# A change to a kernel

A Trainium2 kernel in raw Bass. Each change is traced through the code before it is run; then its result is given, and at the end why.

## The inputs

From the reference program:

~~~python
D_MODEL = 1024
BATCH = 1
SEQ = 512
DEPTH = 1
CHUNK = 64
N_MEM = 256
HEAD_DIM = 64
D_MIX = D_MODEL
FOX_HEADS = D_MIX // 2 // HEAD_DIM
CHK_HEADS = D_MIX // 2 // HEAD_DIM
D_FOX = FOX_HEADS * HEAD_DIM
D_CHK = CHK_HEADS * HEAD_DIM
LEFT_CHUNKS = 8
BAND = (LEFT_CHUNKS + 1) * CHUNK
MAX_REL = 128
N_REL = 2 * MAX_REL + 1
Q_BLOCK = 128
MEM_HEADS = 4
MEM_HEAD_DIM = D_MODEL // MEM_HEADS
D_FF = 4 * D_MODEL
EPS = 1e-6
D_IN = 3 * D_FOX + FOX_HEADS + 3 * D_CHK
D_MIX_2 = D_MODEL
ATT_HEADS = 8
ATT_KV_HEADS = 2
ATT_HEAD_DIM = 64
WINDOW = 128
ATT_BLOCK = 128
GLA_HEADS = 4
GLA_DK = 64
GLA_DV = 128
GLA_GATE_RANK = 16
GLA_TAU = 16.0
GLA_CHUNK = 64
PEER_HEADS = 8
PEER_QDIM = 256
N_KEYS = 128
N_EXPERTS = N_KEYS * N_KEYS
PEER_TOPK = 16
PEER_BLOCK = 128
NORM_EPS = 1e-6
ATT_Q_W = ATT_HEADS * ATT_HEAD_DIM
ATT_KV_W = ATT_KV_HEADS * ATT_HEAD_DIM
GLA_QK_W = GLA_HEADS * GLA_DK
GLA_V_W = GLA_HEADS * GLA_DV
IN_WIDTH = sum(IN_SIZES)
_drawn_inputs = setup_inputs
def setup_inputs(seed=0):
    out = dict(first_inputs(seed))
    for name, value in second_inputs(seed + 1).items():
        if name != "x":
            out[name + "_2"] = value
    return out
def setup_inputs(seed=0):
    import zlib
    import numpy as np
    out = dict(_drawn_inputs(seed))
    spreads = {}
    factors = {'b_ada_2': 6.126,
     'norm1_w_2': 8.0,
     'attn_sinks_2': 8.0,
     'gla_gate_bias_2': 8.0,
     'gla_norm_w_2': 8.0,
     'norm2_w_2': 8.0,
     'peer_wq_2': 7.655,
     'peer_subkeys_2': 7.643,
     'peer_u_2': 8.0,
     'peer_v_2': 7.606,
     'final_norm_w_2': 2.736}
    for name, (base, spread) in spreads.items():
        noise = np.random.default_rng([zlib.crc32(name.encode()), seed]).standard_normal(out[name].shape)
        drawn = base * np.exp(spread * noise) if base else spread * noise
        out[name] = __import__('jax').numpy.asarray(drawn.astype(out[name].dtype))
    for name, factor in factors.items():
        out[name] = (out[name] * factor).astype(out[name].dtype)
    return out
~~~

## The kernel

This version passes the check below. Parts that the changes do not touch are left out, as marked.

~~~python
import math
from contextlib import ExitStack
import numpy as np
import concourse.bass as bass
from concourse import mybir
F32 = mybir.dt.float32
F32R = mybir.dt.float32r
BF16 = mybir.dt.bfloat16
U32 = mybir.dt.uint32
ALU = mybir.AluOpType
ACT = mybir.ActivationFunctionType
AX = mybir.AxisListType
P = 128
TOK = 512
NB = TOK // P
D = 1024
KT = D // P
COLS = 512
HALF = 256
EPS = 1e-6
NEG = -1e30
HEADS = 8
HD = 64
SPAN = 64
MAX_REL = 128
REL_W = TOK + P - 1
MEM = 256
MB = MEM // P
MEM_HEADS = 4
MEM_HD = D // MEM_HEADS
FF_T = 4 * D // P // 2
SWA_HEADS = 8
# ... lines 33 to 37 left out
FADE_SWA, FADE_DVE = 5, 6
# ... lines 39 to 46 left out
RING = 8
# ... lines 48 to 52 left out
W_SLOTS = 3
# ... lines 54 to 57 left out
C_ROUND, G_ROUND = 16, FF_T + 2 * NB
C_CHK, G_CHK = C_IN + 6, G_IN + 12
C_GV, C_AQ, C_GLR, C_AKV, C_GQ, C_GG = (C_IN2 + i for i in (0, 2, 4, 5, 6, 8))
G_GV, G_AQ, G_GLR, G_AK, G_AV, G_GQ, G_GG = (G_IN2 + i for i in (0, 4, 8, 9, 10, 14, 18))
# ... lines 62 to 70 left out
SCALED = [N_MIX, N_Y, N_MEMPRE, N_MEMY, N_FF, N_ATT2]
# ... lines 72 to 86 stand in the diff
        def sb(name, shape, dt=F32):
            return ctx.enter_context(nc.sbuf_tensor(name, shape, dt))
        def sem(name):
            return ctx.enter_context(nc.semaphore(name))
        pair = [ctx.enter_context(nc.psum_tensor(f"bank{2 * i}_{2 * i + 1}", [P, 2 * COLS], F32)) for i in range(4)]
        bank = [pair[i // 2][:, i % 2 * COLS:(i % 2 + 1) * COLS] for i in range(8)]
        X = sb("x_res", [P, NB, D])
        XN = sb("x_norm", [P, NB, D])
        def below(*shapes):
            with ExitStack() as inner:
                return [inner.enter_context(nc.sbuf_tensor(name, shape, dt)) for name, shape, dt in shapes]
        HTH, = below(("h_T_high", [P, KT, TOK], F32R))
        HT = sb("h_T", [P, KT, TOK])
        HTL, = below(("h_T_low", [P, KT, TOK], F32R))
        GATE = sb("gate_rows", [P, 2, D])
# ... lines 102 to 104 left out
        W = sb("weights", [P, W_SLOTS, KT * COLS])
        _, WFL, WFH = below(("mixer_parts", [P, 14848], F32), ("w_forget_low", [P, KT * 72], F32R),
                            ("w_forget_high", [P, KT * 72], F32R))
        FHH, FHL = below(("hidden_high", [P, FF_T, TOK], F32R), ("hidden_low", [P, FF_T, TOK], F32R))
        AREA = sb("area", [P, 16384])
        SCR = sb("scratch", [P, 4096])
        GROW = sb("gain_row", [P, D])
        NWROW = sb("gla_norm_row", [P, COLS])
        ident = sb("ident", [P, P])
        identb = sb("ident_bf", [P, P], BF16)
        ones = sb("ones", [P, P])
        epsc = sb("eps_col", [P, 1])
        onesb = sb("ones_bf", [P, COLS], BF16)
        winb = sb("window_mask", [P, 2 * P], BF16)
        headsel = sb("head_select", [P, HEADS])
        gcol = sb("gain_cols", [P, 7, KT])
        bfcol = sb("forget_bias", [P, 1])
        gbcol = sb("gate_bias", [P, 2])
        bada = sb("b_ada_cols", [P, 48])
        mod = sb("mod_cols", [P, 48])
# ... lines 125 to 134 stand in the diff
        prstd = sb("post_rstd", [P, 3, NB])
        ssy = sb("gla_sum_sq", [P, NB, GLA_HEADS])
        rsy = sb("gla_rstd", [P, NB, GLA_HEADS])
        def area(lo, n, **dims):
            v = AREA[:, lo:lo + n]
            return v.rearrange("p (a b) -> p a b", **dims) if dims else v
        fqT, fkT, cqT, ckT = (area(2048 * i, 2048, b=TOK) for i in range(4))
        wf = area(14848, KT * 72)
# ... lines 143 to 150 stand in the diff
        aqT, akT, av = area(0, 2048, b=TOK), area(2048, 512), area(2560, 512, b=P)
# ... lines 152 to 162 left out
        def query_T(b, i):
# ... lines 164 to 166 left out
                return pqT12[:, i, b - 1, :]
# ... lines 168 to 177 stand in the diff
            return G_CHK <= g < G_CHK + 12 or G_GQ <= g < G_OUT2
# ... lines 179 to 199 left out
        def scr(lo, n, dt=None, **dims):
# ... lines 201 to 238 left out
        proj_done, proj_out = sem("proj_done"), sem("proj_out")
# ... lines 240 to 242 left out
        head_ready, sc_done, mx_ready, p_ready = map(sem, ("head_ready", "sc_done", "mx_ready", "p_ready"))
        pt_done, pt_ready, pv_done, y_done = map(sem, ("pt_done", "pt_ready", "pv_done", "y_done"))
# ... lines 245 to 258 left out
        act_step, dve_step, pool_step = sem("act_step"), sem("dve_step"), sem("pool_step")
        block = ctx.enter_context(nc.Block())
        def columns(name, first, step=1):
# ... lines 262 to 289 left out
        def _(sp):
# ... lines 291 to 298 left out
            sp.dma_start(sinks[:], A["sinks"].partition_broadcast(P)).then_inc(consts_landed, 16)
            rows = 0
            for c in range(C_END):
# ... lines 302 to 307 left out
                sp.dma_start(to, chunks[c]).then_inc(w_landed[c % W_SLOTS], 16)
# ... lines 309 to 315 left out
                if c == C_IN + 5:
                    sp.dma_start(GROW[:], A["gain_rows"][0].partition_broadcast(P)).then_inc(rows_landed, 16)
# ... lines 318 to 331 stand in the diff
                    sp.dma_start(GROW[:], A["gain_rows"][1].partition_broadcast(P)).then_inc(row1_landed, 16)
# ... lines 333 to 357 left out
        def _(pool):
            steps = [0]
            def link(ins):
                steps[0] += 1
                ins.then_inc(pool_step, 1)
                pool.wait_ge(pool_step, steps[0])
            def split(c):
                raw, high, low = split_parts(c)
                pool.wait_ge(w_landed[c % W_SLOTS], 16 * (c // W_SLOTS + 1))
                link(pool.tensor_copy(high, raw))
                pool.tensor_tensor(low, raw, high.bitcast(F32), ALU.subtract).then_inc(w_split, 1)
# ... lines 369 to 407 left out
            def keys(l):
# ... lines 409 to 411 left out
                to, raw, fades = (level_half(t, l, 0) for t in (gk2[:, l % 2], gkT, fade[l]))
                if l < 2:
                    ins = pool.tensor_tensor(gk2[:, l], gkT, fade[l], ALU.mult)
                else:
                    ins = pool.tensor_tensor(to, raw, fades, ALU.mult)
# ... lines 417 to 423 stand in the diff
                k, turn = r % RING, turn_of(b, r)
# ... lines 425 to 430 left out
                if turn > 0:
                    pool.wait_ge(u_free[k], turn)
                index = bass.IndirectOffsetOnAxis(ap=expert[:, b % 2, r:r + 1], axis=0)
                pool.indirect_dma_start(up_slot(b, r), None, A["peer_u"], index).then_inc(u_landed[k], 16)
            def down_row(b, r):
# ... lines 436 to 438 left out
                if turn > 0:
                    pool.wait_ge(v_free[k], turn)
# ... lines 441 to 448 left out
        def _(act):
            steps = [0]
            def link(ins):
                steps[0] += 1
                ins.then_inc(act_step, 1)
                act.wait_ge(act_step, steps[0])
# ... lines 455 to 498 left out
            def evac_post(s, first, following):
                for half in range(2):
                    for b in range(NB):
# ... lines 502 to 513 left out
                        if half == 1:
                            act.wait_ge(proj_out, g + 1)
                            link(act.activation(t, t, ACT.Identity, bias=psq[:, s, b, 0:1]))
                            act.activation(t, t, ACT.Sqrt, scale=1.0 / D, bias=epsc[:]).then_inc(post_ready, 1)
# ... lines 518 to 527 left out
                if following == N_ATT2:
# ... lines 529 to 532 left out
                    turned(N_ATT2, 2, scol[:, 0, :], mod[:, 0:8])
# ... lines 534 to 559 stand in the diff
            act.wait_ge(consts_landed, 112)
            transposed(N_MIX, gcol[:, GC_MIX, :])
            for j in range(4):
                evac(G_IN + j, fqT[:, j, :], scale=HD ** -0.5)
# ... lines 564 to 567 left out
            link(act.activation(fe, fe, ACT.Exp, scale=-1.0))
            act.activation(fe, fe, ACT.Ln, bias=1.0).then_inc(f_log, 1)
            for j in range(4):
# ... lines 571 to 590 stand in the diff
                                   accum_out=ssq[:, i:i + 1]).then_inc(mem_squared, 1)
            def squares_y(b, half):
                i = STATS[N_Y][half] + b
                ins = act.activation(HT[:, 2 * b + half, :], XN[:, b, half * COLS:(half + 1) * COLS], ACT.Square,
                                     accum_out=ssq[:, i:i + 1])
# ... lines 596 to 602 stand in the diff
            for i in range(NB):
                root(STATS[N_Y][0] + i, D // 2)
            for k in range(KT):
# ... lines 606 to 612 stand in the diff
                evac(G_MK[j], mkT[:, j, :], width=MEM)
# ... lines 614 to 620 left out
            for j in range(4, 8):
                evac(G_MK[j], mkT[:, j, :], width=MEM)
            for n in range(2):
                for b in range(MB):
                    evac(G_MV + MB * n + b, mv[:, b, n * COLS:(n + 1) * COLS])
# ... lines 626 to 632 stand in the diff
            act.activation(crow, crow, ACT.Silu).then_inc(c_ready, 1)
            for r in range(2):
# ... lines 635 to 639 left out
                if r == 0:
                    for i in range(2 * NB):
                        act.wait_ge(proj_done, G_FF2 + i + 1)
                        act.copy(XN[:, i % NB, (i // NB) * COLS:(i // NB + 1) * COLS], bank[i][:]).then_inc(proj_out, 1)
# ... lines 644 to 655 left out
            act.activation(fade[0], fade[0], ACT.Ln, bias=1.0).then_inc(z_log, 1)
            for b in range(NB):
                evac(G_AV + b, av[:, b, :], width=P, lo=P)
            def faded(l):
                if l < FADE_DVE:
                    act.wait_ge(fade_in, l + 1)
                    link(act.activation(fade[l], fade[l], ACT.Abs))
                else:
                    m = GLA_HALVES[l]
                    if l == 8:
                        act.wait_ge(gq_ready, 3)
                        act.wait_ge(gk_ready, 3)
                    for j in range(2):
                        for lo in range(0, TOK, 2 * m):
                            ins = act.activation(fade[l][:, j, lo:lo + 2 * m], decay[:, j, lo:lo + 2 * m], ACT.Abs, scale=-1.0,
# ... lines 671 to 691 stand in the diff
                    act.copy(GATE[:, i, half * COLS:(half + 1) * COLS], bank[6 + half][:]).then_inc(gate_ready, 1)
            def quadrants(l, b):
# ... lines 694 to 696 left out
                src = level_scores(NB * l + b)
                to = attd[:, b, :].rearrange("p (i t) -> p i t", i=GLA_HEADS)
# ... lines 699 to 701 left out
            def cross(i):
                act.wait_ge(ga_done, NB * 8 + i + 1)
                act.copy(atto[:, i, :].rearrange("p (i c) -> p i c", i=GLA_HEADS), cross_scores(i)).then_inc(ga_out, 1)
# ... lines 705 to 851 left out
        def _(pe):
# ... lines 853 to 902 left out
            def plain_tok(c, x, b, ps):
                pe.wait_ge(w_landed[c % W_SLOTS], 16 * (c // W_SLOTS + 1))
                for k in range(KT):
                    ins = pe.matmul(ps, x[:, k, b * P:(b + 1) * P], W[:, c % W_SLOTS, k * COLS:(k + 1) * COLS],
# ... lines 907 to 973 stand in the diff
            transposes(N_MIX, XN, NB)
# ... lines 975 to 978 left out
                            k == 0, k == KT - 1)
# ... lines 980 to 997 stand in the diff
            def memory_keys(lo, hi):
                for j in range(lo, hi):
                    w, ps = plain_half(C_MK[j // 2]), begin(G_MK[j])[:, 0:MEM]
                    for k in range(KT):
                        if j == 0:
                            pe.wait_ge(ht_ready, KT * N_MEM + k + 1)
# ... lines 1004 to 1010 stand in the diff
            pe.wait_ge(xn_ready, BLOCKS[N_Y] + 4)
            transposes(N_Y, XN, NB)
# ... lines 1013 to 1028 left out
            pe.wait_ge(xn_ready, BLOCKS[N_MEMPRE] + 4)
# ... lines 1030 to 1037 stand in the diff
                tiles_tok(C_MO + 2 * n, G_MO + NB * n, h, NB, by_block=(n == 1))
# ... lines 1039 to 1105 left out
            pe.wait_ge(proj_out, G_GLR + 1)
            for j in range(2):
                pe.matmul(bank[4 + j][:], up[:, j * P:(j + 1) * P], glrT, start=True, stop=True).then_inc(z_done, 1)
            for b in range(NB):
                w, ps = arrived(C_AKV), begin(G_AV + b)
                for k in range(KT):
                    ins = three(ps[:, 0:HALF], [t[:, k, b * P:(b + 1) * P] for t in h], [t[:, k * HALF:(k + 1) * HALF] for t in w],
# ... lines 1113 to 1126 stand in the diff
            def gate_row(i):
# ... lines 1128 to 1133 left out
            def level_free(n):
# ... lines 1135 to 1137 left out
                elif l < MASKED_DVE:
                    pe.wait_ge(ga_masked, (l - 1) * NB + b + 1)
# ... lines 1140 to 1146 stand in the diff
                    kk, qq = gkT, gqT
# ... lines 1148 to 1206 left out
                def turn(n, rows, first=False, last=False):
                    done = summed.index((b, rows[0]))
                    for i, r in enumerate(rows):
                        pe.wait_ge(wdiag_ready, n * len(rows) + (done + i + 1))
                        pe.wait_ge(v_landed[r % RING], n * 16 + 16 * (turn_of(b, r) + 1))
                        for half in range(2):
                            ins = pe.matmul(bank[half][:], wdiag[:, (done + i) % 4, :], vring[r % RING][:, half * COLS:(half + 1) * COLS],
                                            start=(first and i == 0), stop=(last and i == len(rows) - 1))
                        ins.then_inc(v_free[r % RING], 1)
# ... lines 1216 to 1290 left out
        def _(dve):
            steps = [0]
            def link(ins):
                steps[0] += 1
                ins.then_inc(dve_step, 1)
                dve.wait_ge(dve_step, steps[0])
# ... lines 1297 to 1306 left out
            def split(*cs):
                for c in cs:
                    raw, high, low = split_parts(c)
                    dve.wait_ge(w_landed[c % W_SLOTS], 16 * (c // W_SLOTS + 1))
                    link(dve.tensor_copy(high, raw))
                    dve.tensor_tensor(low, raw, high.bitcast(F32), ALU.subtract).then_inc(w_split_v, 1)
# ... lines 1313 to 1345 left out
            def add_post(s, landed, value, following):
                dve.wait_ge(landed, value)
                for b in range(NB):
# ... lines 1349 to 1357 left out
                    dve.tensor_tensor(X[:, b, :], X[:, b, :], XN[:, b, :], ALU.add).then_inc(x_ready, 1)
# ... lines 1359 to 1368 left out
                reciprocal_root(following, NB - 1)
# ... lines 1370 to 1414 stand in the diff
            def modulate(r):
                dve.wait_ge(ada_landed[r % 3], 16 * (r // 3 + 1))
                dve.tensor_tensor_reduce(out=ada[:, r % 3, :], in0=ada[:, r % 3, :], in1=crow, scale=1.0, scalar=0.0,
                                         op0=ALU.mult, op1=ALU.add, accum_out=mod[:, r:r + 1]).then_inc(ada_used, 1)
# ... lines 1419 to 1424 left out
            link(dve.memset(fr, 1.0))
# ... lines 1426 to 1450 stand in the diff
                link(dve.reciprocal(rstd[:, i:i + 1], ssq[:, i:i + 1]))
                dve.tensor_scalar(MX[:, b, :], MX[:, b, :], rstd[:, i:i + 1], None, ALU.mult).then_inc(xn_ready, 1)
# ... lines 1453 to 1456 left out
            split_T(N_Y, gcol[:, GC_Y, :])
# ... lines 1458 to 1464 stand in the diff
            for i in range(2 * C_ROUND):
                r, j = i // C_ROUND, i % C_ROUND
                if j < FF_T // 2:
                    for t in (2 * j, 2 * j + 1):
                        src = bank[(G_FF1 + G_ROUND * r + t) % 4][:]
                        dve.wait_ge(squared, FF_T * r + t + 1)
                        link(dve.tensor_copy(FHH[:, t, :], src))
                        dve.tensor_tensor(FHL[:, t, :], src, FHH[:, t, :].bitcast(F32), ALU.subtract).then_inc(proj_out, 1)
# ... lines 1473 to 1499 left out
            def fading(l):
                m = GLA_HALVES[l]
                src = decay.rearrange("p j (g r) -> p j g r", r=2 * m)
                dst = fade[l].rearrange("p j (g r) -> p j g r", r=2 * m)
                for j in range(2):
                    ins = dve.tensor_tensor(dst[:, j], src[:, j], src[:, j, :, m - 1:m].broadcast_to(src[:, j].shape), ALU.subtract)
                ins.then_inc(fade_in, 1)
            def queries(l):
                dve.wait_ge(fade_out, l + 1)
                if l >= 2:
                    dve.wait_ge(ga_done, NB * l)
                to, raw, fades = (level_half(t, l, 1) for t in (gq2[:, l % 2], gqT, fade[l]))
                if l < 2:
                    ins = dve.tensor_tensor(gq2[:, l], gqT, fade[l], ALU.mult)
# ... lines 1514 to 1537 stand in the diff
                if b == 0 and l >= 2:
                    queries(l)
# ... lines 1540 to 1542 left out
                mask, to = levelmask[:, l:l + 1, :], attd[:, b, :].rearrange("p (i t) -> p i t", i=GLA_HEADS)
# ... lines 1544 to 1551 left out
            def mixer_norm(b):
                dve.wait_ge(go_sq, b + 1)
                dve.tensor_reduce(ssy[:, b, :], masked[:, b, :].rearrange("p (h e) -> p h e", h=GLA_HEADS), AX.X, ALU.add).then_inc(go_ss, 1)
# ... lines 1555 to 1752 left out
def column(v, width=P):
# ... lines 1754 to 1775 left out
    ak, av, gq, gk, gv, gg, glr = np.split(w_in_2[:, 512:], np.cumsum([128, 128, 256, 256, 512, 512]), axis=1)
# ... lines 1777 to 1807 left out
~~~

## The check

Each version is built for the chip and then run in the instruction-level simulator with its race detector on. The run must end, and the outputs must be finite and agree with the reference within bounds. A version can fail by a data race, a semaphore race, a deadlock, NaN or inf, wrong values, a read of memory that it has not written, or a refusal by the build. The simulator fills memory that was never written with NaN and refuses most reads of bytes that still belong to an earlier tile.

## Change 1, to the kernel above

~~~diff
--- before.py
+++ after.py
@@ -72,15 +72,17 @@
 STATS = {N_MIX: 0, N_Y: (6, 10), N_MEM: 4, N_MEMPRE: 14, N_FF: 18, N_ATT2: 22, N_PEER: 26}
 BLOCKS = {N_MIX: 0, N_MEM: 4, N_Y: 6, N_MEMPRE: 10, N_FF: 14, N_ATT2: 18, N_PEER: 22}
 (GC_MIX, GC_Y, GC_MEMKV, GC_MEMPRE, GC_FF, GC_ATT2, GC_PEER) = range(7)
-U_FOX, U_CHK, U_MEM, U_SWA, U_END = 0, 32, 64, 80, 112
-def unit(u):
-    if u < U_CHK:
-        return "fox", u // NB, u % NB, (u % NB + 1) * P
-    if u < U_MEM:
-        return "chk", (u - U_CHK) // NB, u % NB, (u % NB + 1) * P
-    if u < U_SWA:
-        return "mem", (u - U_MEM) // NB, u % NB, MEM
-    return "swa", (u - U_SWA) // NB, u % NB, (P if u % NB == 0 else 2 * P)
+S_FOX, S_CHK, S_MEM, S_SWA, S_END = 0, 16, 32, 40, 56
+def heads_of(s):
+    b = s % NB
+    if s < S_MEM:
+        first = 2 * ((s - (S_CHK if s >= S_CHK else S_FOX)) // NB)
+        return ("chk" if s >= S_CHK else "fox"), (first, first + 1), b, (b + 1) * P
+    if s < S_SWA:
+        first = 2 * ((s - S_MEM) // NB)
+        return "mem", (first, first + 1), b, MEM
+    first = (s - S_SWA) // NB
+    return "swa", (first, first + SWA_HEADS // 2), b, (P if b == 0 else 2 * P)
 def build(nc, A, out):
     ctx = ExitStack()
     with ctx:
@@ -125,10 +127,10 @@
         scol = sb("scale_cols", [P, 2, KT])
         sinks = sb("sinks", [P, SWA_HEADS])
         up = sb("gate_up", [GLA_RANK, 2 * P])
-        nmax = sb("neg_max", [P, U_END])
-        rsum = sb("row_sum", [P, U_END])
-        rinv = sb("row_inv", [P, U_END])
-        skx = sb("sink_exp", [P, U_END])
+        nmax = sb("neg_max", [P, 2 * S_END])
+        rsum = sb("row_sum", [P, 2 * S_END])
+        rinv = sb("row_inv", [P, 2 * S_END])
+        skx = sb("sink_exp", [P, 2 * S_END])
         ssq = sb("sum_sq", [P, 40])
         rstd = sb("rstd", [P, 40])
         psq = sb("post_sum_sq", [P, 3, NB, 2])
@@ -143,8 +145,8 @@
         fv, cv = area(8192, 2048, b=COLS), area(10240, 2048, b=COLS)
         cpos = AREA[:, 12288:12544].bitcast(BF16)
         cneg = AREA[:, 12544:12800].bitcast(BF16)
-        cposh = [AREA[:, 12800 + 256 * i:13056 + 256 * i].bitcast(BF16) for i in range(2)]
-        cnegh = [AREA[:, 13312 + 256 * i:13568 + 256 * i].bitcast(BF16) for i in range(2)]
+        clow = AREA[:, 12800:13056].bitcast(BF16)
+        selones = AREA[:, 15872:16384].bitcast(BF16).rearrange("p (h c) -> p h c", h=HEADS)
         relb = area(13824, 2048, b=COLS)
         MX, memT = area(0, 2048, b=D), area(2048, 2048, b=MEM)
         mkT, mv, mqT = area(4096, 2048, b=MEM), area(6144, 2048, b=D), area(8192, 4096, b=TOK)
@@ -168,10 +170,18 @@
             return pqT3a[:, i, :] if i < 4 else pqT3[:, i - 4, :]
         subT = W[:, 1, 2048:4096].rearrange("p (a b) -> p a b", b=N_KEYS)
         left = NWROW[:].rearrange("p (a b) -> p a b", b=N_KEYS)
-        prob, probT, biased = (SCR[:, lo:lo + n].rearrange("p (a b) -> p a b", b=COLS)
-                               for lo, n in ((0, 2048), (2048, 1024), (3072, 1024)))
-        def score_bank(u):
-            return bank[(2, 7)[u % 2]] if u < U_CHK or u >= U_SWA else bank[(0, 1, 2, 7)[u % 4]]
+        prob = SCR[:, 0:2048].rearrange("p (a b) -> p a b", b=COLS)
+        def turned_probs(s):
+            lo, width = (2048 + 1024 * (s % 2), COLS) if s < S_MEM else (2048 + 512 * (s % 2), HALF)
+            return SCR[:, lo:lo + 2 * width].rearrange("p (a b) -> p a b", b=width)
+        def score_pair(s):
+            t = pair[1 + s % 2 if s >= S_SWA else 1 if s < S_CHK else (s + 1) % 2]
+            return t.rearrange("p (i c) -> p i c", i=2)[:, :, 0:heads_of(s)[3]]
+        def turn_pair(s):
+            t = pair[2] if s < S_SWA else bank[7]
+            return t.rearrange("p (i c) -> p i c", i=2)[:, :, 0:heads_of(s)[3]]
+        def mix_bank(s):
+            return bank[6 + s % 2] if s < S_SWA else bank[6]
         def turn_bank(b, i):
             return bank[(4, 2, 4, 6)[b] + i]
         def woven_proj(g):
@@ -318,14 +328,14 @@
                     for i in range(4):
                         sp.dma_start(NWROW[:, i * P:(i + 1) * P], A["gla_norm"].partition_broadcast(P)).then_inc(rows_landed, 16)
                 if c == C_OUT:
-                    sp.wait_ge(sc_done, U_CHK)
+                    sp.wait_ge(sc_done, 2 * S_CHK)
                     sp.dma_start(MX, A["mem"]).then_inc(mem_landed, 16)
                 if c in (C_OUT - 2, C_OUT):
                     for h in range(4) if c < C_OUT else range(4, HEADS):
                         if h == 2:
                             sp.wait_ge(f_done, 1)
                         if h >= 4:
-                            sp.wait_ge(mx_ready, U_CHK + NB * (h - 3))
+                            sp.wait_ge(mx_ready, 2 * (S_CHK + NB * (h // 2 - 1)))
                         sp.dma_start(relb[:, h % 4, :], bass.AP(A["rel"].tensor, h * REL_W, [[1, P], [1, TOK]])).then_inc(rel_landed[h % 4], 16)
                 if c == C_MO:
                     sp.wait_ge(x_ready, NB)
@@ -417,7 +427,7 @@
                 ins.then_inc(gk_ready, 1)
             for l in range(len(GLA_HALVES)):
                 keys(l)
-            pool.wait_ge(y_done, U_END)
+            pool.wait_ge(y_done, S_END)
             pool.wait_ge(go_ready, NB)
             pool.iota(iota, [[1, CAND]], 0, 0, allow_small_or_imprecise_dtypes=True).then_inc(claimed, 1)
             def up_row(b, r):
@@ -534,26 +544,29 @@
                     normed(following, NB - 1)
                     turned(N_ATT2, 3, scol[:, 0, :], mod[:, 0:8])
             def attention(lo, hi, woven=None):
-                for u in range(lo, hi + 4):
-                    v = u - 4
-                    if v >= lo:
-                        n = unit(v)[3]
+                def exponential(s, i):
+                    kind, heads, b, n = heads_of(s)
+                    u = 2 * s + i
+                    act.wait_ge(mx_ready, u + 1)
+                    if i == 0 and s - 2 >= lo:
+                        act.wait_ge(pt_done, s - 1)
+                    if kind == "swa":
+                        act.activation(skx[:, u:u + 1], sinks[:, heads[i]:heads[i] + 1], ACT.Exp, bias=nmax[:, u:u + 1])
+                    act.activation(prob[:, u % 4, 0:n], score_pair(s)[:, i, :], ACT.Exp, bias=nmax[:, u:u + 1],
+                                   accum_out=rsum[:, u:u + 1]).then_inc(p_ready, 1)
+                for s in range(lo, hi + 2):
+                    if s < hi:
+                        exponential(s, 0)
+                    v = s - 1
+                    if lo <= v < hi:
                         act.wait_ge(pt_done, v + 1)
                         if v - 2 >= lo:
                             act.wait_ge(pv_done, v - 1)
-                        act.copy(probT[:, v % 2, 0:n], bank[3 + v % 2][:, 0:n]).then_inc(pt_ready, 1)
+                        act.copy(turned_probs(v)[:, :, 0:heads_of(v)[3]], turn_pair(v)).then_inc(pt_ready, 1)
+                    if s < hi:
+                        exponential(s, 1)
                     if woven is not None:
-                        woven(u)
-                    if u < hi:
-                        kind, h, b, n = unit(u)
-                        src = biased[:, u % 2, 0:n] if kind == "chk" else score_bank(u)[:, 0:n]
-                        act.wait_ge(mx_ready, u + 1)
-                        if u - 4 >= lo:
-                            act.wait_ge(pt_done, u - 3)
-                        if kind == "swa":
-                            act.activation(skx[:, u:u + 1], sinks[:, h:h + 1], ACT.Exp, bias=nmax[:, u:u + 1])
-                        act.activation(prob[:, u % 4, 0:n], src, ACT.Exp, bias=nmax[:, u:u + 1],
-                                       accum_out=rsum[:, u:u + 1]).then_inc(p_ready, 1)
+                        woven(s)
             act.wait_ge(eps_ready, 1)
             for b in range(NB):
                 squares(N_MIX, b)
@@ -571,20 +584,20 @@
                 evac(G_IN + 4 + j, fkT[:, j, :])
             for b in range(NB):
                 evac(G_IN + 8 + b, fv[:, b, :])
-            def chunk_projections(u):
-                n = u // 2 - 1
-                if u % 2 == 0 and 0 <= n < 4:
+            def chunk_projections(s):
+                n = s - 1
+                if 0 <= n < 4:
                     evac(G_CHK + n, cqT[:, n, :], scale=HD ** -0.5)
-                elif u % 2 == 0 and 4 <= n < 8:
+                elif 4 <= n < 8:
                     evac(G_CHK + n, ckT[:, n - 4, :])
-                elif u % 4 == 0 and 8 <= n < 16:
+                elif 8 <= n < 16 and n % 2:
                     evac(G_CHK + 8 + (n - 9) // 2, cv[:, (n - 9) // 2, :])
-                if u % 4 == 0 and U_CHK + 8 <= u <= U_CHK + 20:
-                    if u == U_CHK + 8:
-                        act.wait_ge(y_done, U_CHK)
-                    squares_y((u - U_CHK - 8) // 4, 0)
-                if u in (U_CHK + 22, U_CHK + 24):
-                    b = (u - U_CHK - 22) // 2
+                if s % 2 == 0 and S_CHK + 4 <= s <= S_CHK + 10:
+                    if s == S_CHK + 4:
+                        act.wait_ge(y_done, S_CHK)
+                    squares_y((s - S_CHK - 4) // 2, 0)
+                if s in (S_CHK + 11, S_CHK + 12):
+                    b = s - S_CHK - 11
                     i = STATS[N_MEM] + b
                     act.wait_ge(mem_landed, 16)
                     act.activation(AREA[:, 2048 + D * b:2048 + D * (b + 1)], MX[:, b, :], ACT.Square,
@@ -596,7 +609,7 @@
                 if half == 1:
                     link(ins)
                     root(i, D // 2)
-            attention(U_FOX, U_MEM, chunk_projections)
+            attention(S_FOX, S_MEM, chunk_projections)
             act.wait_ge(mem_squared, MB)
             for i in range(MB):
                 root(STATS[N_MEM] + i, D)
@@ -606,7 +619,7 @@
                 act.wait_ge(tp_done, KT * N_MEM + k + 1)
                 act.activation(memT[:, k, :], bank[4 + k % 4][:, 0:MEM], ACT.Copy,
                                scale=gcol[:, GC_MEMKV, k:k + 1]).then_inc(ht_ready, 1)
-            act.wait_ge(y_done, U_MEM)
+            act.wait_ge(y_done, S_MEM)
             for b in range(NB):
                 squares_y(b, 1)
             for j in range(4):
@@ -626,7 +639,7 @@
             transposed(N_MEMPRE, gcol[:, GC_MEMPRE, :])
             for j in range(8):
                 evac(G_MQ + j, mqT[:, j, :], scale=MEM_HD ** -0.5)
-            attention(U_MEM, U_SWA)
+            attention(S_MEM, S_SWA)
             transposed(N_MEMY, None)
             evac_post(1, G_MO, N_FF)
             act.wait_ge(c_landed, 16)
@@ -671,21 +684,21 @@
                                                  bias=decay[:, j, lo + m - 1:lo + m])
                     link(ins)
                 act.activation(fade[l], fade[l], ACT.Exp, scale=-1.0 / GLA_TAU).then_inc(fade_out, 1)
-            def gate_projections(u):
-                l = (u - U_SWA - 2) // 4
-                if (u - U_SWA) % 4 == 2 and 0 <= l < FADE_SWA:
-                    faded(l)
-                n = (u - U_SWA) // 2 - 1
-                if (u - U_SWA) % 2 == 0 and 0 <= n < 2:
+            def gate_projections(s):
+                r = s - S_SWA
+                if r % 2 == 1 and r // 2 < FADE_SWA:
+                    faded(r // 2)
+                n = r - 1
+                if 0 <= n < 2:
                     evac(G_GQ + n, gqT[:, n, :], scale=HD ** -0.5)
-                elif (u - U_SWA) % 2 == 0 and 2 <= n < 4:
+                elif 2 <= n < 4:
                     evac(G_GQ + n, gkT[:, n - 2, :])
-                elif (u - U_SWA) % 4 == 0 and U_SWA + 12 <= u <= U_SWA + 24:
-                    b = (u - U_SWA) // 4 - 3
+                elif r % 2 == 0 and 6 <= r <= 12:
+                    b = r // 2 - 3
                     act.wait_ge(proj_done, G_GG + b + 1)
                     act.activation(gg[:, b, :], proj_bank(G_GG + b)[:], ACT.Silu).then_inc(proj_out, 1)
-            attention(U_SWA, U_END, gate_projections)
-            act.wait_ge(pv_done, U_END)
+            attention(S_SWA, S_END, gate_projections)
+            act.wait_ge(pv_done, S_END)
             def gate_row(i):
                 for half in range(2):
                     act.wait_ge(gate_done, 2 * i + half + 1)
@@ -907,67 +920,75 @@
                                     start=(k == 0), stop=(k == KT - 1))
                 return ins
             def attention(lo, hi, woven=None):
-                def scores(u):
-                    kind, h, b, n = unit(u)
-                    ps = score_bank(u)[:, 0:n]
-                    if kind in ("fox", "swa"):
-                        if u - 2 >= lo:
-                            pe.wait_ge(p_ready, u - 1)
-                    elif u - 4 >= lo:
-                        pe.wait_ge(p_ready, u - 3)
+                def scores(s):
+                    kind, heads, b, n = heads_of(s)
+                    ps = score_pair(s)
+                    if s == S_CHK + 1:
+                        pe.wait_ge(proj_out, G_CHK + 12)
+                    before = s - 1 if s <= S_CHK else s - 2
+                    if before >= lo:
+                        pe.wait_ge(p_ready, 2 * (before + 1))
                     q = slice(b * P, (b + 1) * P)
-                    if kind == "fox":
-                        r = slice((h % 2) * HD, (h % 2 + 1) * HD)
-                        pe.wait_ge(head_ready, h + 1)
-                        pe.matmul(ps, fqT[r, h // 2, q], fkT[r, h // 2, 0:n], start=True, stop=False)
-                        pe.matmul(ps, cposh[h % 2][0:72, q], onesb[0:72, 0:n], start=False, stop=False)
-                        pe.matmul(ps, onesb[0:72, 0:P], cnegh[h % 2][0:72, 0:n], start=False, stop=False)
-                        ins = pe.matmul(score_bank(u)[:, n - P:n], identb[:], winb[:, P:2 * P], start=False, stop=True)
-                    elif kind == "chk":
-                        r = slice((h % 2) * HD, (h % 2 + 1) * HD)
-                        ins = pe.matmul(ps, cqT[r, h // 2, q], ckT[r, h // 2, 0:n], start=True, stop=True)
-                    elif kind == "mem":
-                        for c in range(2):
-                            ins = pe.matmul(ps, mqT[:, 2 * h + c, q], mkT[:, 2 * h + c, :], start=(c == 0), stop=(c == 1))
-                    else:
-                        r = slice((h // 4) * HD, (h // 4 + 1) * HD)
-                        pe.matmul(ps, aqT[r, h % 4, q], akT[r, (b + 1) * P - n:(b + 1) * P], start=True, stop=False)
-                        ins = pe.matmul(ps, identb[:], winb[:, 2 * P - n:2 * P], start=False, stop=True)
-                    ins.then_inc(sc_done, 1)
-                def turn(u):
-                    n = unit(u)[3]
-                    pe.wait_ge(p_ready, u + 1)
-                    if u - 2 >= lo:
-                        pe.wait_ge(pt_ready, u - 1)
-                    for j in range(n // P):
-                        ins = pe.transpose(bank[3 + u % 2][:, j * P:(j + 1) * P], prob[:, u % 4, j * P:(j + 1) * P], ident[:])
+                    if kind == "mem":
+                        for i, h in enumerate(heads):
+                            for c in range(2):
+                                ins = pe.matmul(ps[:, i, :], mqT[:, 2 * h + c, q], mkT[:, 2 * h + c, :], start=(c == 0), stop=(c == 1))
+                            ins.then_inc(sc_done, 1)
+                        return
+                    for i, h in enumerate(heads):
+                        r = slice(i * HD, (i + 1) * HD)
+                        if kind == "fox":
+                            pe.matmul(ps[:, i, :], fqT[r, h // 2, q], fkT[r, h // 2, 0:n], start=True, stop=False)
+                        elif kind == "chk":
+                            pe.matmul(ps[:, i, :], cqT[r, h // 2, q], ckT[r, h // 2, 0:n], start=True, stop=True).then_inc(sc_done, 1)
+                        else:
+                            pe.matmul(ps[:, i, :], aqT[r, heads[0], q], akT[r, (b + 1) * P - n:(b + 1) * P], start=True, stop=False)
+                    for i, h in enumerate(heads):
+                        if kind == "fox":
+                            blocks = ps[:, i, :].rearrange("p (j c) -> p j c", c=P)
+                            pe.matmul(blocks, cpos[0:72, q], selones[0:72, h:h + 1, :].broadcast_to([72, n // P, P]), start=False, stop=False)
+                            pe.matmul(ps[:, i, :], selones[0:72, h, :], cneg[0:72, 0:n], start=False, stop=False)
+                            pe.matmul(ps[:, i, n - P:n], identb[:], winb[:, P:2 * P], start=False, stop=True).then_inc(sc_done, 1)
+                        elif kind == "swa":
+                            pe.matmul(ps[:, i, :], identb[:], winb[:, 2 * P - n:2 * P], start=False, stop=True).then_inc(sc_done, 1)
+                def turn(s):
+                    n = heads_of(s)[3]
+                    pe.wait_ge(p_ready, 2 * s + 2)
+                    if s - 1 >= lo:
+                        pe.wait_ge(pt_ready, s)
+                    for i in range(2):
+                        for j in range(n // P):
+                            ins = pe.transpose(turn_pair(s)[:, i, j * P:(j + 1) * P], prob[:, (2 * s + i) % 4, j * P:(j + 1) * P], ident[:])
                     ins.then_inc(pt_done, 1)
-                def mix(u):
-                    kind, h, b, n = unit(u)
-                    pe.wait_ge(pt_ready, u + 1)
-                    if u - 2 >= lo:
-                        pe.wait_ge(y_done, u - 1)
-                    for j in range(n // P):
-                        if kind == "fox":
-                            v = fv[:, j, h * HD:(h + 1) * HD]
-                        elif kind == "chk":
-                            v = cv[:, j, h * HD:(h + 1) * HD]
-                        elif kind == "mem":
-                            v = mv[:, j, h * MEM_HD:(h + 1) * MEM_HD]
-                        else:
-                            v = av[:, b + 1 - n // P + j, (h // 4) * HD:(h // 4 + 1) * HD]
-                        ins = pe.matmul(bank[5 + u % 2][:, 0:v.shape[-1]], probT[:, u % 2, j * P:(j + 1) * P], v,
-                                        start=(j == 0), stop=(j == n // P - 1))
+                def mix(s):
+                    kind, heads, b, n = heads_of(s)
+                    pe.wait_ge(pt_ready, s + 1)
+                    before = s - 1 if kind == "swa" else s - 2
+                    if before >= lo:
+                        pe.wait_ge(y_done, before + 1)
+                    w = MEM_HD if kind == "mem" else HD
+                    for i, h in enumerate(heads):
+                        for j in range(n // P):
+                            if kind == "fox":
+                                v = fv[:, j, h * HD:(h + 1) * HD]
+                            elif kind == "chk":
+                                v = cv[:, j, h * HD:(h + 1) * HD]
+                            elif kind == "mem":
+                                v = mv[:, j, h * MEM_HD:(h + 1) * MEM_HD]
+                            else:
+                                v = av[:, b + 1 - n // P + j, i * HD:(i + 1) * HD]
+                            ins = pe.matmul(mix_bank(s)[:, i * w:(i + 1) * w], turned_probs(s)[:, i, j * P:(j + 1) * P], v,
+                                            start=(j == 0), stop=(j == n // P - 1))
                     ins.then_inc(pv_done, 1)
-                for u in range(lo, hi + 4):
-                    if u < hi:
-                        scores(u)
-                    if lo <= u - 3 < hi:
-                        turn(u - 3)
-                    if u - 4 >= lo:
-                        mix(u - 4)
+                for s in range(lo, hi + 2):
+                    if s < hi:
+                        scores(s)
+                    if lo <= s - 2:
+                        mix(s - 2)
+                    if lo <= s - 1 < hi:
+                        turn(s - 1)
                     if woven is not None:
-                        woven(u)
+                        woven(s)
             h = (HTH, HTL)
             pe.wait_ge(ident_ready, 1)
             pe.wait_ge(xn_ready, BLOCKS[N_MIX] + 4)
@@ -980,18 +1001,16 @@
             ins.then_inc(f_done, 1)
             tiles_T(C_IN + 2, G_IN + 4, h, 4, TOK)
             tiles_tok(C_IN + 4, G_IN + 8, h, NB)
-            def chunk_projections(u):
-                n = (u - 1) // 2
-                if u % 2 and n < 8:
+            def chunk_projections(n):
+                if n < 8:
                     tile_T(C_CHK + n // 2, G_CHK + n, h, n % 2 * P, P, TOK)
-                elif u % 2 and n < 16:
+                elif n < 16:
                     tok_half(C_CHK + 4, G_CHK + 8, h, (n - 8) // 2, n % 2, NB)
-                elif u == U_CHK:
-                    pe.wait_ge(proj_out, G_CHK + 12)
             pe.wait_ge(proj_out, G_CHK)
+            pe.wait_ge(head_ready, 1)
             pe.wait_ge(f_log, 1)
             pe.wait_ge(masks_ready, 1)
-            attention(U_FOX, U_MEM, chunk_projections)
+            attention(S_FOX, S_MEM, chunk_projections)
             def plain_half(c):
                 pe.wait_ge(w_landed[c % W_SLOTS], 16 * (c // W_SLOTS + 1))
                 return W[:, c % W_SLOTS, 0:KT * HALF]
@@ -1004,7 +1023,7 @@
                         at = k * HALF + j % 2 * P
                         ins = pe.matmul(ps, w[:, at:at + P], memT[:, k, :], start=(k == 0), stop=(k == KT - 1))
                     ins.then_inc(proj_done, 1)
-            pe.wait_ge(y_done, U_MEM)
+            pe.wait_ge(y_done, S_MEM)
             pe.wait_ge(xn_ready, BLOCKS[N_MEM] + MB)
             transposes(N_MEM, MX, MB)
             memory_keys(0, 4)
@@ -1030,8 +1049,8 @@
             transposes(N_MEMPRE, XN, NB)
             tiles_T(C_MQ, G_MQ, h, 8, TOK, wait=KT * N_MEMPRE)
             pe.wait_ge(proj_out, G_MO)
-            attention(U_MEM, U_SWA)
-            pe.wait_ge(y_done, U_SWA)
+            attention(S_MEM, S_SWA)
+            pe.wait_ge(y_done, S_SWA)
             transposes(N_MEMY, XN, NB)
             pe.wait_ge(ht_ready, KT * (N_MEMY + 1))
             for n in range(2):
@@ -1113,14 +1132,14 @@
                                 k == 0, k == KT - 1)
                 ins.then_inc(proj_done, 1)
             pe.wait_ge(proj_out, G_GQ)
-            def gate_projections(u):
-                n = (u - U_SWA - 1) // 2
-                if (u - U_SWA) % 2 and n < 4:
+            def gate_projections(s):
+                n = s - S_SWA
+                if n < 4:
                     tile_T(C_GQ + n // 2, G_GQ + n, h, n % 2 * P, P, TOK)
-                elif (u - U_SWA) % 2 and n < 12:
+                elif n < 12:
                     tok_half(C_GG, G_GG, h, (n - 4) // 2, n % 2, NB)
             pe.wait_ge(z_log, 1)
-            attention(U_SWA, U_END, gate_projections)
+            attention(S_SWA, S_END, gate_projections)
             def part(k, q, ki, qi, h):
                 r = slice((h % 2) * HD, (h % 2 + 1) * HD)
                 return k[r, h // 2, ki * P:(ki + 1) * P], q[r, h // 2, qi * P:(qi + 1) * P]
@@ -1140,7 +1159,7 @@
                 else:
                     pe.wait_ge(ga_copied, (l - MASKED_DVE) * NB + b + 1)
             pe.wait_ge(proj_out, G_OUT2)
-            pe.wait_ge(y_done, U_END)
+            pe.wait_ge(y_done, S_END)
             for n in range(8 * NB):
                 l, b = n // NB, n % NB
                 if l == 0:
@@ -1370,45 +1389,47 @@
                 if s == 2:
                     split_turned(2)
                     split_turned(3)
-            def head_decays(h):
-                dve.tensor_scalar(cposh[h % 2][0:72, :], cpos[0:72, :], headsel[0:72, h:h + 1], None, ALU.mult)
-                dve.tensor_scalar(cnegh[h % 2][0:72, :], cneg[0:72, :], headsel[0:72, h:h + 1], None, ALU.mult).then_inc(head_ready, 1)
             def attention(lo, hi, woven=None):
-                for u in range(lo, hi + 4):
+                for s in range(lo, hi + 2):
                     if woven is not None:
-                        woven(u)
-                    if u < hi:
-                        kind, h, b, n = unit(u)
-                        dve.wait_ge(sc_done, u + 1)
-                        src, mx = score_bank(u)[:, 0:n], nmax[:, u:u + 1]
-                        if kind == "chk":
-                            if b == 0:
+                        woven(s)
+                    if s < hi:
+                        kind, heads, b, n = heads_of(s)
+                        if kind == "chk" and b == 0:
+                            first = heads[0] % 4
+                            for h in heads:
                                 dve.wait_ge(rel_landed[h % 4], 16 * (h // 4 + 1))
-                                link(dve.memset(relb[0:SPAN, h % 4, 0:SPAN], NEG))
-                            if u - 2 >= lo:
-                                dve.wait_ge(p_ready, u - 1)
-                            link(dve.tensor_tensor_reduce(out=biased[:, u % 2, 0:n], in0=src, in1=relb[:, h % 4, n - 1::-1],
-                                                          scale=1.0, scalar=-3e38, op0=ALU.add, op1=ALU.max, accum_out=mx))
-                            dve.tensor_scalar(mx, mx, -1.0, None, ALU.mult).then_inc(mx_ready, 1)
-                        elif kind == "swa":
-                            link(dve.tensor_reduce(mx, src, AX.X, ALU.max))
-                            dve.tensor_scalar(mx, mx, sinks[:, h:h + 1], -1.0, ALU.max, ALU.mult).then_inc(mx_ready, 1)
-                        else:
-                            dve.tensor_reduce(mx, src, AX.X, ALU.max, negate=True).then_inc(mx_ready, 1)
-                        if kind == "fox" and b == 0 and 1 <= h < HEADS - 1:
-                            head_decays(h + 1)
-                    v = u - 4
+                            link(dve.memset(relb[0:SPAN, first:first + 2, 0:SPAN], NEG))
+                        for i, h in enumerate(heads):
+                            u = 2 * s + i
+                            dve.wait_ge(sc_done, u + 1)
+                            src, mx = score_pair(s)[:, i, :], nmax[:, u:u + 1]
+                            if kind == "chk":
+                                link(dve.tensor_tensor_reduce(out=src, in0=src, in1=relb[:, h % 4, n - 1::-1],
+                                                              scale=1.0, scalar=-3e38, op0=ALU.add, op1=ALU.max, accum_out=mx))
+                                dve.tensor_scalar(mx, mx, -1.0, None, ALU.mult).then_inc(mx_ready, 1)
+                            elif kind == "swa":
+                                link(dve.tensor_reduce(mx, src, AX.X, ALU.max))
+                                dve.tensor_scalar(mx, mx, sinks[:, h:h + 1], -1.0, ALU.max, ALU.mult).then_inc(mx_ready, 1)
+                            else:
+                                dve.tensor_reduce(mx, src, AX.X, ALU.max, negate=True).then_inc(mx_ready, 1)
+                    v = s - 2
                     if v >= lo:
-                        kind, h, b, n = unit(v)
-                        dve.wait_ge(p_ready, v + 1)
+                        kind, heads, b, n = heads_of(v)
+                        both = slice(2 * v, 2 * v + 2)
+                        dve.wait_ge(p_ready, 2 * v + 2)
                         if kind == "swa":
-                            link(dve.tensor_tensor(rsum[:, v:v + 1], rsum[:, v:v + 1], skx[:, v:v + 1], ALU.add))
-                        link(dve.reciprocal(rinv[:, v:v + 1], rsum[:, v:v + 1]))
+                            link(dve.tensor_tensor(rsum[:, both], rsum[:, both], skx[:, both], ALU.add))
+                        link(dve.reciprocal(rinv[:, both], rsum[:, both]))
                         dve.wait_ge(pv_done, v + 1)
                         w = MEM_HD if kind == "mem" else HD
-                        at = h * w + (COLS if kind == "chk" else 0)
-                        dve.tensor_scalar(XN[:, b, at:at + w], bank[5 + v % 2][:, 0:w], rinv[:, v:v + 1], None,
-                                          ALU.mult).then_inc(y_done, 1)
+                        if kind == "swa":
+                            to = XN[:, b, 0:COLS].rearrange("p (i c) -> p i c", i=2)[:, :, heads[0] * HD:(heads[0] + 1) * HD]
+                        else:
+                            at = heads[0] * w + (COLS if kind == "chk" else 0)
+                            to = XN[:, b, at:at + 2 * w].rearrange("p (i c) -> p i c", i=2)
+                        dve.tensor_tensor(to, mix_bank(v)[:, 0:2 * w].rearrange("p (i c) -> p i c", i=2),
+                                          rinv[:, both, None].broadcast_to([P, 2, w]), ALU.mult).then_inc(y_done, 1)
             normed(N_MIX)
             split_T(N_MIX, gcol[:, GC_MIX, :])
             split(*(C_IN + i for i in (3, 5)))
@@ -1426,25 +1447,26 @@
             link(dve.tensor_tensor_scan(fc, fe, fz, 0.0, ALU.mult, ALU.add))
             for part in range(3):
                 rows = slice(32 * part, 32 * part + HEADS)
-                low = cposh[0][0:72, :]
+                low = clow[0:72, :]
                 link(dve.tensor_copy(low, fc))
                 dve.tensor_copy(cpos[rows, :], low[rows, :])
                 dve.tensor_scalar(cneg[rows, :], low[rows, :], -1.0, None, ALU.mult)
                 link(dve.tensor_tensor(fr, fc, low, ALU.subtract))
                 link(dve.tensor_copy(fc, fr))
-            head_decays(0)
-            head_decays(1)
+            for h in range(HEADS):
+                ins = dve.tensor_scalar(selones[:, h, :], onesb[:, 0:P], headsel[:, h:h + 1], None, ALU.mult)
+            ins.then_inc(head_ready, 1)
             split(C_CHK + 1)
-            def chunk_splits(u):
-                if u == 7 or u == 17:
-                    split(C_CHK + (3 if u == 7 else 5))
+            def chunk_splits(s):
+                if s == 3 or s == 8:
+                    split(C_CHK + (3 if s == 3 else 5))
             def norm_y(b, half):
                 i = STATS[N_Y][half] + b
                 y = XN[:, b, half * COLS:(half + 1) * COLS]
                 dve.wait_ge(ss_ready, i + 1)
                 link(dve.reciprocal(rstd[:, i:i + 1], ssq[:, i:i + 1]))
                 return dve.tensor_scalar(y, y, rstd[:, i:i + 1], None, ALU.mult)
-            attention(U_FOX, U_MEM, chunk_splits)
+            attention(S_FOX, S_MEM, chunk_splits)
             for b in range(MB):
                 i = STATS[N_MEM] + b
                 dve.wait_ge(ss_ready, i + 1)
@@ -1458,7 +1480,7 @@
             add_post(0, rows_landed, 80, N_MEMPRE)
             split_T(N_MEMPRE, gcol[:, GC_MEMPRE, :])
             split(C_MQ + 1, C_MQ + 3)
-            attention(U_MEM, U_SWA)
+            attention(S_MEM, S_SWA)
             split_T(N_MEMY)
             split(C_MO + 3)
             add_post(1, row1_landed, 16, N_FF)
@@ -1514,24 +1536,24 @@
                 else:
                     ins = dve.tensor_tensor(to, raw, fades, ALU.mult)
                 ins.then_inc(gq_ready, 1)
-            def gate_rows(u):
-                l = (u - U_SWA - 1) // 4
-                if (u - U_SWA) % 4 == 1 and l < FADE_SWA:
-                    fading(l)
-                if u in (U_SWA + 29, U_SWA + 31):
+            def gate_rows(s):
+                r = s - S_SWA
+                if r % 2 == 0 and r // 2 < FADE_SWA:
+                    fading(r // 2)
+                if r in (14, 15):
                     dve.wait_ge(proj_done, G_OUT2)
-                    queries((u - U_SWA - 29) // 2)
-                if u in (U_SWA + 20, U_SWA + 27):
-                    i = (u - U_SWA - 20) // 7
+                    queries(r - 14)
+                if r in (10, 13):
+                    i = (r - 10) // 3
                     for k in range(KT):
                         at = 16 + 24 * i + k
                         ins = dve.tensor_scalar(diag[i][:, k * P:(k + 1) * P], ident[:], mod[:, at:at + 1], None, ALU.mult)
                     ins.then_inc(diag_ready, 1)
-                if (u - U_SWA) % 4 == 2 and U_SWA + 18 <= u <= U_SWA + 30:
-                    b = (u - U_SWA - 18) // 4
+                if r % 2 == 1 and 9 <= r <= 15:
+                    b = (r - 9) // 2
                     dve.wait_ge(proj_out, G_GG + b + 1)
                     dve.tensor_tensor(gg[:, b, :], gg[:, b, :], NWROW[:], ALU.mult).then_inc(gg_ready, 1)
-            attention(U_SWA, U_END, gate_rows)
+            attention(S_SWA, S_END, gate_rows)
             dve.wait_ge(level_ready, 1)
             for n in range(MASKED_DVE * NB):
                 l, b = n // NB, n % NB
~~~

### Trace

1. Hunks in order.
- `heads_of`: steps of two heads; fox 0–15, chk 16–31, mem 32–39, swa 40–55.
- `nmax`, `rsum`, `rinv`, `skx`: 2·56 = 112 columns, as before.
- `cposh`/`cnegh` give way to `clow` and `selones` (AREA 15872:16384).
- `score_pair`, `turn_pair`, `mix_bank`, `turned_probs`: new banks and SCR ranges.
- SP: `sc_done` 32, `mx_ready` 40/48. Pool: `y_done` 56.
- ACT attention loop, `chunk_projections`, `y_done` waits, `gate_projections`.
- PE `scores`, `turn`, `mix`, woven projections, one `head_ready` wait.
- DVE attention (chk bias written into PSUM), `selones` writes, `chunk_splits`, `gate_rows`.

2. Does `selones` overlap live bytes? 512 fp32 hold 8 × 128 bf16. `relb` ends at 13824 + 2048 = 15872. The `below` group puts WFL at 14848:15424 and WFH at 15424:16000, so `selones` covers the last 128 words of WFH. PE reads the forget weights up to `f_done`. The last ACT write of `fe` increments `f_log`, and PE then waits on `head_ready`. The waits from `f_done` to ACT and from `f_log` to DVE are in lines left out. With them, `selones` is written through AREA after WFH's last read and before PE's first.

3. Are the new reads written first? `selones[:, h, :]` reads `onesb[:, 0:P]` and `headsel[:, h:h + 1]` on 128 partitions; the printed old lines read 0:72 only, and DVE did not read `onesb`. Their writers are left out. PE now reads `cpos[0:72]`, `cneg[0:72]`; the printed loop writes rows 0–7, 32–39, 64–71, each pass followed by two `link`s, and the fill of the other rows is left out. `head_ready` rides on the eighth `selones` write, and the Trainium skill, "PSUM — Partial Sum Buffer", gives VectorE's queue as strict FIFO.

4. Score banks. Fox steps all use `pair[1]`, head 0 in bank 2, head 1 in bank 3. `scores(1)` has `before` = 0 and waits `p_ready` 2, both exponentials of step 0. `scores(16)` is `pair[17 % 2]` = pair 1 and waits 32. `scores(17)` is pair 0; it waits `proj_out` G_CHK + 12, the last woven evacuation. `scores(18)` returns to pair 1 and waits 34, covering step 16. Swa: step 40 pair 1, step 41 pair 2, step 55 waits 108 for step 53. The first step on each pair follows `proj_out` G_MO, or `proj_out` G_GQ and `z_log`, the latter freeing banks 4 and 5.

5. Can two engines meet in one bank? DVE touches head i after `sc_done` u + 1, attached to that head's last matmul; ACT follows `mx_ready` u + 1. While DVE works on bank 2, PE writes bank 3; while ACT reads bank 2, DVE is on bank 3. The two 64-row matmuls of a step come from different row tiles but land in different banks. Banks in use: fox scores 2–3, turn 4–5, mix 6–7; chk/mem scores 0–3; swa scores 2–5, mix 6, turn 7. `proj_bank` for woven groups is left out; banks 0–1 are the ones unclaimed in fox and swa.

6. Single-buffered turn and mix. `turn(s)` waits `pt_ready` s, the copy of step s − 1. Swa `bank[7]` splits into 2 × 256 and n ≤ 256 fits. The ACT copy of v waits `pt_done` v + 1 and `pv_done` v − 1, which frees `turned_probs` parity: 2048:3072 and 3072:4096 for s < 32, 2048:2560 and 2560:3072 later. `prob` slot (2s + i) % 4 was read by `turn(s - 2)`, closed by `pt_done` s − 1. `mix(2)` on bank 6 waits `y_done` 1; swa `mix(41)` waits `y_done` 41 for step 40.

7. Two groups in one mix bank. Head 0's group runs start to stop before head 1's `start=True`. The same skill page says that flag clears written-bits, not data, so head 0's finished columns survive. Mem fills 2 × 256 = 512 columns, exactly one bank.

8. Is there a cycle? PE trip s: scores(s), mix(s−2), turn(s−1), woven(s). ACT: exp(s,0), copy(s−1), exp(s,1), woven(s). DVE: woven(s), maxima(s), output(s−2). Trip 5: `scores(5)` needs exp(4,1), behind copy(3), which needs `turn(3)` of PE trip 4. `mix(3)` needs copy(3) and `y_done` 2 from DVE trip 3. `turn(4)` needs `p_ready` 10 and `pt_ready` 4, both from ACT trip 4. Swa `mix(43)` in PE trip 45 needs `y_done` 43 from DVE trip 44, which needs `mix(42)` of PE trip 44. Last trips: turn(55) in trip 56, mix(55) in trip 57, `y_done` reaches 56.

9. Woven work. ACT evacuates n = s − 1, one trip behind PE; `cv` blocks finish at PE n = 9, 11, 13, 15 and leave at ACT s = 10, 12, 14, 16, ahead of the wait in `scores(17)` and of `mix(16)` in trip 18. `scores(16)` reads `cqT[:, 0]`, `ckT[:, 0]`, evacuated in ACT trips 1 and 5, behind `p_ready` 32. Gates: PE ends block b at n = 5, 7, 9, 11; ACT takes it at r = 6, 8, 10, 12; DVE at r = 9, 11, 13, 15. `diag` at r = 13 follows `sc_done` of r = 12, issued after PE's last woven group n = 11; what `diag` aliases is left out.

10. SP waits. MX overwrites `fqT`; `sc_done` 32 is the last fox score. Slots 0, 1 of `relb` serve steps 16–19, whose maxima end at `mx_ready` 40 = 2·(16 + 4·1). Slots 2, 3 serve steps 20–23: 48 = 2·(16 + 4·2). DVE step 24 waits `rel_landed` 32 on both slots before the memset.

11. Values. The first decay matmul gives Σ_r cpos[r, q]·sel[r, h], the second Σ_r sel[r, h]·cneg[r, k], the same sums as before. Swa heads (f, f + 4) take rows i·64, `aqT` index f, output column i·256 + f·64 = h·64. Chk output starts at 512 + first·64.

12. Legality. The in-place `tensor_tensor_reduce` writes fp32 to PSUM and has one PSUM input; so has the final `tensor_tensor`. The Trainium skill, "Advanced Engine Details and Errata", allows one instruction to read several banks, which the ACT copy needs. Each matmul output stays within one bank. On a zero-step moving operand, as in `broadcast_to([72, n // P, P])`, the Trainium skill does not say; that point stays open.

13. Weighing. No printed line yields a certain fault. Among the open points: the builder's handling of the broadcast matmul operand, and the unseen writers of `onesb` and `headsel` on partitions 72–127 and their order with DVE. The riskiest new access is `scores(17)` writing banks 0–1 after the woven projections, closed by `pe.wait_ge(proj_out, G_CHK + 12)`. The version is expected to pass.

Verdict before the run: it passes the check (chance of passing: 72 in 100).

### Result

The version passed the check. It also gave the right result on a Trainium2 chip.

## Why change 1 passed

A near version failed with a data race:

~~~text
PsumBankConflict: PSUM bank conflict (core 0): DVE READ(bank2_3) and the earlier PE WRITE(bank2_3) both use PSUM bank 2, partitions 0-31, and nothing orders them: the earlier instruction is PE instruction #4041 and engine DVE is only synchronized with PE instructions through #4013.
Prior Instruction I-11936 :  PE Matmult out=[dt.float32@bank2_3_set+256:[[1024, 128], [1, 256]]] in=[dt.bfloat16@window_mask_set:[[256, 128], [1, 256]], dt.bfloat16@ident_bf_set:[[128, 128], [1, 128]]] start_tensor_calc=False stop_tensor_calc=True tile_size=(128, 128) tile_position=(0, 0)  update:S[sc_done]++1
[cut]
~~~

From that version to this one (the hunks that bear on the fault; 3 others are left out):

~~~diff
--- before.py
+++ after.py
@@ -176,9 +176,11 @@
             return SCR[:, lo:lo + 2 * width].rearrange("p (a b) -> p a b", b=width)
         def score_pair(s):
-            if s >= S_SWA:
-                t, lo = pair[1], HALF * (s % 2)
-            else:
-                t, lo = (pair[1] if s < S_CHK else pair[(s + 1) % 2]), 0
-            return t.rearrange("p (i c) -> p i c", i=2)[:, :, lo:lo + heads_of(s)[3]]
+            t = pair[1 + s % 2 if s >= S_SWA else 1 if s < S_CHK else (s + 1) % 2]
+            return t.rearrange("p (i c) -> p i c", i=2)[:, :, 0:heads_of(s)[3]]
+        def turn_pair(s):
+            t = pair[2] if s < S_SWA else bank[7]
+            return t.rearrange("p (i c) -> p i c", i=2)[:, :, 0:heads_of(s)[3]]
+        def mix_bank(s):
+            return bank[6 + s % 2] if s < S_SWA else bank[6]
         def turn_bank(b, i):
             return bank[(4, 2, 4, 6)[b] + i]
@@ -959,11 +959,12 @@
                     for i in range(2):
                         for j in range(n // P):
-                            ins = pe.transpose(bank[4 + i][:, j * P:(j + 1) * P], prob[:, (2 * s + i) % 4, j * P:(j + 1) * P], ident[:])
+                            ins = pe.transpose(turn_pair(s)[:, i, j * P:(j + 1) * P], prob[:, (2 * s + i) % 4, j * P:(j + 1) * P], ident[:])
                     ins.then_inc(pt_done, 1)
                 def mix(s):
                     kind, heads, b, n = heads_of(s)
                     pe.wait_ge(pt_ready, s + 1)
-                    if s - 2 >= lo:
-                        pe.wait_ge(y_done, s - 1)
+                    before = s - 1 if kind == "swa" else s - 2
+                    if before >= lo:
+                        pe.wait_ge(y_done, before + 1)
                     w = MEM_HD if kind == "mem" else HD
                     for i, h in enumerate(heads):
~~~

The easiest place to break was the double buffering of the swa scores. PE issues `scores(s)` once `p_ready` covers step s − 2, so step 41's matmuls can run while DVE and ACT still read step 40. The line `t = pair[1 + s % 2 if s >= S_SWA ...]` puts even steps in banks 2–3 and odd steps in banks 4–5, so concurrent accesses never share a bank.

The near version used `t, lo = pair[1], HALF * (s % 2)`: both parities in banks 2–3, at columns 0 and 256. The message shows a PE write into `bank2_3_set+256` from `window_mask` and `ident_bf`, the closing matmul of an odd swa step, unordered with a DVE read of bank 2. That read is likely the `tensor_reduce` of step 40 against `scores(41)`, which has no `p_ready` wait.

The rule comes from the Trainium skill, "PSUM — Partial Sum Buffer": two engines on one bank and quadrant collide even at disjoint columns. The message applies the same rule.

Taking banks 4–5 moved the swa transposes to `bank[7]` and the mix to `bank[6]`, both single-buffered. `pe.wait_ge(pt_ready, s)` and `pe.wait_ge(y_done, before + 1)` with `before = s - 1` order their reuse.

The trace in hindsight. The forecast was right. Steps 4 to 6 decided it: alternating swa pairs, disjoint banks and the single-buffer waits. Step 13 ranked `scores(17)` riskiest, while the near version broke at the swa scores.



Steps 2, 3, 5 and 9 rested on left-out lines. The result settles the broadcast matmul operand, the `onesb`/`headsel` writers and the `selones` overlap with WFH.

To carry over. When PE runs a step ahead of the DVE or ACT reader of its PSUM output, check that the alternating buffers lie in different banks, not in different columns of one bank. Where a buffer becomes single, check that the reuse wait moves from step s − 2 to s − 1.
